# A change to a kernel

A Trainium2 kernel in raw Bass. Each change is traced through the code before it is run; then its result is given, and at the end why.

## The inputs

From the reference program:

~~~python
D_MODEL = 1024
BATCH = 1
SEQ = 512
DEPTH = 1
DEC_BATCH = 1
DEC_SEQ = 1024
PAST_LEN = 128
GRID_W = 64
N_Q_HEADS = 16
N_KV_HEADS = 4
HEAD_DIM = 64
Q_BLOCK = 128
ROPE_THETA = 10000.0
AXIS_DIM = HEAD_DIM // 2
Q_WIDTH = N_Q_HEADS * HEAD_DIM
KV_WIDTH = N_KV_HEADS * HEAD_DIM
SSM_WIDTH = 512
SSM_GROUP = 16
N_SSM_GROUPS = SSM_WIDTH // SSM_GROUP
SSM_STATE = 64
N_DIRECTIONS = 2
STEP_MIN = 1e-3
STEP_MAX = 1e-1
D_FF = 4 * D_MODEL
EPS = 1e-6
IN_WIDTH = Q_WIDTH + 2 * KV_WIDTH + SSM_WIDTH + 2 * D_MODEL
SPLIT_POINTS = (
    Q_WIDTH,
    Q_WIDTH + KV_WIDTH,
    Q_WIDTH + 2 * KV_WIDTH,
    Q_WIDTH + 2 * KV_WIDTH + SSM_WIDTH,
    Q_WIDTH + 2 * KV_WIDTH + SSM_WIDTH + D_MODEL,
)
kernel_name = "hybrid_gated_s5_axial_gqa_encoder"
_drawn_inputs = setup_inputs
def setup_inputs(seed: int = 0) -> dict:
    key = jax.random.key(seed)
    ks = jax.random.split(key, 24)
    f32 = jnp.float32
    def normal(k, shape, scale):
        return jax.random.normal(k, shape, f32) * scale
    n_idx = jnp.arange(SSM_STATE, dtype=f32)
    lam_shape = (DEPTH, N_DIRECTIONS, N_SSM_GROUPS, SSM_STATE)
    return {
        "x_prompt": jax.random.normal(ks[0], (BATCH, SEQ, D_MODEL), f32),
        "x_sample": jax.random.normal(ks[1], (DEC_BATCH, DEC_SEQ, D_MODEL), f32),
        "norm_mix": 1.0 + normal(ks[2], (DEPTH, D_MODEL), 0.02),
        "w_in": normal(ks[3], (DEPTH, D_MODEL, IN_WIDTH), D_MODEL ** -0.5),
        "q_norm": 1.0 + normal(ks[4], (DEPTH, HEAD_DIM), 0.02),
        "k_norm": 1.0 + normal(ks[5], (DEPTH, HEAD_DIM), 0.02),
        "w_attn_proj": normal(ks[6], (DEPTH, Q_WIDTH, D_MODEL), Q_WIDTH ** -0.5),
        "ssm_lambda_re": -0.5 + normal(ks[7], lam_shape, 0.01),
        "ssm_lambda_im": math.pi * n_idx + normal(ks[8], lam_shape, 0.01),
        "ssm_log_step": jax.random.uniform(ks[9], (DEPTH, N_DIRECTIONS, N_SSM_GROUPS), f32,
                                           math.log(STEP_MIN), math.log(STEP_MAX)),
        "ssm_b_re": normal(ks[10], (DEPTH, N_DIRECTIONS, N_SSM_GROUPS, SSM_STATE, SSM_GROUP), SSM_GROUP ** -0.5),
        "ssm_b_im": normal(ks[11], (DEPTH, N_DIRECTIONS, N_SSM_GROUPS, SSM_STATE, SSM_GROUP), SSM_GROUP ** -0.5),
        "ssm_c_re": normal(ks[12], (DEPTH, N_DIRECTIONS, N_SSM_GROUPS, SSM_GROUP, SSM_STATE), SSM_STATE ** -0.5),
        "ssm_c_im": normal(ks[13], (DEPTH, N_DIRECTIONS, N_SSM_GROUPS, SSM_GROUP, SSM_STATE), SSM_STATE ** -0.5),
        "ssm_d": normal(ks[14], (DEPTH, SSM_WIDTH), 1.0),
        "w_glu_a": normal(ks[15], (DEPTH, SSM_WIDTH, D_MODEL), SSM_WIDTH ** -0.5),
        "w_glu_b": normal(ks[16], (DEPTH, SSM_WIDTH, D_MODEL), SSM_WIDTH ** -0.5),
        "w_out": normal(ks[17], (DEPTH, D_MODEL, D_MODEL), D_MODEL ** -0.5),
        "norm_mlp": 1.0 + normal(ks[18], (DEPTH, D_MODEL), 0.02),
        "w_ff1": normal(ks[19], (DEPTH, D_MODEL, D_FF), D_MODEL ** -0.5),
        "w_ff2": normal(ks[20], (DEPTH, D_FF, D_MODEL), D_FF ** -0.5),
    }
def setup_inputs(seed=0):
    import zlib
    import numpy as np
    out = dict(_drawn_inputs(seed))
    spreads = {}
    factors = {'norm_mix': 8.0, 'q_norm': 8.0, 'k_norm': 8.0, 'ssm_lambda_re': 8.0, 'norm_mlp': 3.251}
    for name, (base, spread) in spreads.items():
        noise = np.random.default_rng([zlib.crc32(name.encode()), seed]).standard_normal(out[name].shape)
        drawn = base * np.exp(spread * noise) if base else spread * noise
        out[name] = __import__('jax').numpy.asarray(drawn.astype(out[name].dtype))
    for name, factor in factors.items():
        out[name] = (out[name] * factor).astype(out[name].dtype)
    return out
~~~

## The kernel

This version passes the check below. Parts that the changes do not touch are left out, as marked.

~~~python
import math
from dataclasses import dataclass
from contextlib import ExitStack
import numpy as np
import concourse.bass as bass
from concourse import mybir
ALU = mybir.AluOpType
ACT = mybir.ActivationFunctionType
AX = mybir.AxisListType
F32 = mybir.dt.float32
F32R = mybir.dt.float32r
F16 = mybir.dt.float16
BF16 = mybir.dt.bfloat16
P = 128
D_MODEL = 1024
D_FF = 4096
HEAD = 64
NQ, NKV = 16, 4
LEN_A, LEN_B = 512, 1024
TOK = LEN_A + LEN_B
BLK = 512
NBLK = TOK // BLK
# ... lines 23 to 26 left out
CHUNK = 8
GROUPS, GC, STATE = 32, 16, 64
# ... lines 29 to 43 left out
BATCH = 4
# ... lines 45 to 54 left out
KH = KD // 2
class Stores:
    def __init__(self, nc, ctx):
# ... lines 58 to 62 left out
        self.attention = [sem(f"stored_attention{s}") for s in range(2)]
# ... lines 64 to 81 left out
class Middle:
    def __init__(self, nc, ctx, st):
        sb = lambda name, shape, dt=F32: ctx.enter_context(nc.sbuf_tensor(name, shape, dt))
        sem = lambda name: ctx.enter_context(nc.semaphore(name))
        half = KD * BLK
        block = self.block = [sb(f"block{c}", [P, 2 * half], F32R) for c in range(NBLK)]
        self.x_hi, self.x_lo = ([b[:, i * half:(i + 1) * half].rearrange("p (k n) -> p k n", k=KD) for b in block]
                                for i in range(2))
        keys = NKV * TOK
        halfwords = [b[:].bitcast(F16) for b in block]
        self.k1, self.k2 = (halfwords[i][:, 0:keys].rearrange("p (h n) -> p h n", h=NKV) for i in range(2))
        place = lambda kv, i: halfwords[kv // 2][:, keys + (2 * (kv % 2) + i) * BLK:keys + (2 * (kv % 2) + i + 1) * BLK]
        self.q1, self.q2 = ([place(kv, i) for kv in range(NKV)] for i in range(2))
        first, second = f32(block[0])[:, half:half + 2 * LEN_A], f32(block[2])
        self.v_raw = [[t_of[:, t * n:(t + 1) * n] for t in range(2)] for t_of, n in ((first, LEN_A), (second, LEN_B))]
        self.nmax = [st.stage[1][:, 16 * s:16 * s + BLK // P // 2].bitcast(F16) for s in range(NKV)]
# ... lines 98 to 102 left out
        self.k_first_in = [sem(f"a_k_first_in{s}") for s in range(2)]
        self.k_head_in = sem("a_k_head_in")
        self.k_in = [sem(f"a_k_in{s}") for s in range(2)]
        self.v_in = sem("a_v_in")
        self.v_turned = sem("a_v_turned")
        self.q_in = [sem(f"a_q_in{s}") for s in range(NKV)]
        self.nmax_in = [sem(f"a_nmax_in{s}") for s in range(NKV)]
        self.ones_set = sem("a_ones_set")
        self.max_mm = sem("a_max_mm")
# ... lines 112 to 125 stand in the diff
    def turn_v(self, pe, bank, i):
        c, t = divmod(i, 2)
        raw = self.v_raw[0 if c == 0 else 1][t]
        for j in range(4):
            kt = j if c == 0 else 4 * (c - 1) + j
            mm = pe.transpose(bank[:, j * P:(j + 1) * P], raw[:, kt * P:(kt + 1) * P], self.ident[:])
# ... lines 132 to 141 stand in the diff
                     self.nmax[s][:]).then_inc(self.nmax_in[s], 16)
    def max_query(self, kv, j):
        return self.q1[kv].rearrange("d (p j) -> d j p", p=P)[:, j]
class Ahead:
    N_MIX = 6
    def __init__(self, nc, ctx, mid):
        sb = lambda name, shape, dt=F32: ctx.enter_context(nc.sbuf_tensor(name, shape, dt))
        sem = lambda name: ctx.enter_context(nc.semaphore(name))
        with nc.sbuf_tensor("a_v", [P, TOK // P, NKV, V_ROW + HEAD], F16) as self.v:
# ... lines 151 to 156 left out
        self.y_hi, self.y_lo = (sb(f"t_y_{n}", [P, 4, BLK], F32R) for n in ("hi", "lo"))
        self.block = mid.block
        halves = lambda b: [b[:, i * KD * BLK:(i + 1) * KD * BLK].rearrange("p (k n) -> p k n", k=KD) for i in range(2)]
        self.a_hi, self.a_lo = halves(mid.block[0]), halves(mid.block[1])
        self.h_hi, self.h_lo = halves(mid.block[2])
# ... lines 162 to 187 left out
    def load_first(self, sp, mix, c):
        t0, _, lo = self.chunk(c)
        sp.dma_start(f32(lo), mix[t0:t0 + 2, :, 0:BLK].rearrange("k p n -> p k n")).then_inc(self.first_in, 16)
    def high(self, act, c, k):
        _, hi, lo = self.chunk(c)
        act.wait_ge(self.first_in, 16 * self.N_MIX)
        half = act.activation(hi[:, k], f32(lo[:, k]), ACT.Copy)
        if k == 1:
            half.then_inc(self.mixhi_ready, 1)
    def low(self, dve, c, k):
        _, hi, lo = self.chunk(c)
        dve.wait_ge(self.mixhi_ready, c + 1)
        half = dve.tensor_tensor(lo[:, k], f32(lo[:, k]), f32(hi[:, k]), ALU.subtract)
        if k == 1:
            half.then_inc(self.mixlo_ready, 1)
def store_outputs(sp, mix_y, y, b_groups, done, chunk_toks=range(CHUNK)):
    for t in chunk_toks:
        for pos, k0, n in ((0, 0, CH_A), (LEN_A, CH_A, CH_B)):
            sp.dma_start(mix_y[:, b_groups, pos + t * n:pos + (t + 1) * n],
                         y[t * GC:(t + 1) * GC, :, k0:k0 + n]).then_inc(done, 16)
# ... lines 208 to 256 left out
def project(nc, block, st, sh, twice, x_t, w_in, gain, ones_d, qk_gain, head_mean_d, tables_d, lam_d, step_d, b_d, c_d, d_d,
            sign_d, ident_d, proj, roped):
    with ExitStack() as ctx:
# ... lines 260 to 270 left out
        r_words = [sb(f"p1_{n}", [P, 2, BLK]) for n in ("r_hi", "r_lo")]
        r_hi, r_lo = (t[:].rearrange("p s n -> p (s n)")[:, 0:BLK].bitcast(F16).rearrange("p (s n) -> p s n", s=2)
# ... lines 273 to 301 left out
        X_PARTS = ((0, 1, 3, 5, KD), (0, 2, 4, 6, KD), (0, 2, 4, 6, KD))
# ... lines 303 to 316 left out
        stored = st.u_v
# ... lines 318 to 330 left out
        hi_out = [sem(f"p1_hi_out{s}") for s in range(2)]
        lo_out = [sem(f"p1_lo_out{s}") for s in range(2)]
# ... lines 333 to 345 left out
        cols = lambda b: slice(b * BLK, (b + 1) * BLK)
# ... lines 347 to 373 left out
        def _(sp):
            def load_w(m, s):
                sp.dma_start(w_raw[s][:], w_in[m]).then_inc(w_in_s[s], 16)
            def load_x(b, j):
                k0, k1 = X_PARTS[b][j:j + 2]
                sp.dma_start(slots[b][:, k0:k1], x_t[b][:, k0:k1]).then_inc(x_in[b][j], 16)
# ... lines 380 to 405 left out
            wait_read(0, KD)
            sp.dma_start(sh.cc, c_d).then_inc(cc_in, 16)
# ... lines 408 to 415 stand in the diff
                        s = r // NBLK
                        sp.wait_ge(wlo_ready, 2 * i + (s + 3))
                        load_w(2 * i + (s + 4), s)
                    k = r - ROPE_LAG
                    if has(i, k, behind, own):
                        sp.wait_ge(qn_ready, 6 * i + (k + 1))
                        for p in range(2):
# ... lines 423 to 433 stand in the diff
                    sp.wait_ge(evicted, 6 * i + (6 + 3 * s + 3))
                    if i == QK_PAIRS:
                        sp.wait_ge(polar_ready, 5 + s)
                    sp.dma_start(proj[2 * i + s], stage[s][:]).then_inc(stored[s], 16)
            all_pairs(sp, pair)
            for s in range(2):
                sp.wait_ge(hi_out[s], 16 * (NQK // 2))
                sp.wait_ge(lo_out[s], 16 * (NQK // 2))
# ... lines 442 to 445 left out
        def _(act):
# ... lines 447 to 491 left out
            def pair(i, behind, own):
# ... lines 493 to 503 left out
                for r in range(6):
                    k = r - SUM_LAG
                    if has(i, k, behind, own):
                        act.wait_ge(sum_ready, 6 * i + (k + 1))
                        if not first or k >= 2:
                            act.wait_ge(hi_out[k % 2], 48 * i + 16 * (k // 2))
                        act.activation(r_hi[:, k % 2], qn[:, k % 2], ACT.Copy).then_inc(hi_ready, 1)
# ... lines 511 to 541 left out
        def _(pool):
# ... lines 543 to 557 left out
            both = lambda t: (t[:, 0], t[:, 1])
# ... lines 559 to 616 left out
        def _(dve):
# ... lines 618 to 680 left out
            def low_half(i, k):
                n = 6 * i
                dve.wait_ge(hi_ready, n + (k + 1))
                if not (is_first(i) and k < 2):
                    dve.wait_ge(lo_out[k % 2], 48 * i + 16 * (k // 2))
                dve.tensor_tensor(r_lo[:, k % 2], qn[:, k % 2], r_hi[:, k % 2],
                                  ALU.subtract).then_inc(lo_ready, 1)
            def cosine(i, k, kind):
                n, s, tok = 6 * i, k % 2, cols(k % 3)
# ... lines 690 to 697 left out
                dve.tensor_tensor(u, qn[:, s], table[:, 0, tok], ALU.mult).then_inc(cos_ready, 1)
            def sine_sum(i, k):
                n, s, tok = 6 * i, k % 2, cols(k % 3)
                dve.wait_ge(sw_in[s], 96 * i + (32 * (k // 2) + 32))
                dve.tensor_tensor(sw[:, s], sw[:, s], table[:, 1, tok], ALU.mult).then_inc(sin_ready, 1)
                dve.wait_ge(cos_ready, n + (k + 1))
                dve.wait_ge(sin_ready, n + (k + 1))
                dve.tensor_tensor(qn[:, s], stage[k % 6 // 3][:, tok], sw[:, s], ALU.add).then_inc(sum_ready, 1)
# ... lines 706 to 719 left out
            def pair(i, behind, own, kinds=(0, 0), rows=range(6)):
                first = is_first(i)
                for r in rows:
                    s, b = divmod(r, NBLK)
                    dve.wait_ge(summed, 6 * i + (r + 1))
                    if b == 0 and not own and not (isinstance(i, int) and i == QK_PAIRS):
                        dve.wait_ge(stored[s], 16 * i - 16 * QK_PAIRS)
# ... lines 727 to 843 left out
def gates_and_states(nc, block, st, sh, mid, ps, w_in, proj, mix, roped, lag_d, bw_d, done):
    with ExitStack() as ctx:
# ... lines 846 to 902 left out
        stored = st.gates
# ... lines 904 to 907 left out
        cols = lambda c: slice(c * BLK, (c + 1) * BLK)
# ... lines 909 to 925 left out
        def _(sp):
# ... lines 927 to 945 left out
            def load_rows(b):
                after = b.next()
                sp.wait_ge(in_ready, b.times(1, 1))
                for l in range(CHUNK):
                    rows = slice(l * GC, (l + 1) * GC)
                    sp.dma_start(lag_rows[rows], lag_d[l, :, group_slice(after)].rearrange(
                        "x g n -> x (g n)").unsqueeze(0).broadcast_to([GC, 2, W])).then_inc(rows_in.sem, 16)
# ... lines 953 to 958 left out
            for c in range(NBLK):
                sp.sem_inc(stored[c], 16)
            for c in range(NBLK):
# ... lines 962 to 966 left out
                sp.dma_start(proj[GA_T - 1][:, cols(c)], st.stage[1][:, cols(c)]).then_inc(st.u_v[1], 16)
            sp.wait_ge(st.u_v[1], N_UV + 16 * (NBLK - 1))
            def batch(b, first, last):
                def store_gate(r):
                    sp.wait_ge(evicted, b.times(GB, r + 3))
                    sp.dma_start(proj[b.times(2, GA_T + r // NBLK)][:, cols(r % NBLK)],
                                 gate[:, r % 2]).then_inc(stored[r % NBLK], 16)
# ... lines 974 to 988 left out
                if first:
                    load_w(1)
                    rows_out.wait(sp, 16 * (CHUNK + 2 * GROUPS // CHUNK))
# ... lines 992 to 1017 left out
        def _(act):
# ... lines 1019 to 1027 left out
            for s in range(2):
                act.wait_ge(done.hi_out[s], done.n_out)
                act.wait_ge(done.lo_out[s], done.n_out)
# ... lines 1031 to 1044 left out
            def batch(b, first, last):
                def evict(r):
                    act.wait_ge(summed, b.times(GB, r + 1))
                    act.wait_ge(stored[(r - 2) % NBLK], b.times(32, 16 * ((r + 1) // NBLK) + 16))
# ... lines 1049 to 1075 left out
            act.wait_ge(mid.ones_set, NKV)
# ... lines 1077 to 1083 left out
        def _(pool):
# ... lines 1085 to 1122 left out
            for s in range(2):
                pool.wait_ge(done.hi_out[s], done.n_out)
                pool.wait_ge(done.lo_out[s], done.n_out)
# ... lines 1126 to 1135 left out
            for kv in range(NKV):
                pool.wait_ge(summed, BATCHES * GB - 2 + kv // 2)
                pool.memset(mid.q2[kv][HEAD:P], 0.0).then_inc(mid.ones_set, 1)
            pool.memset(mid.k2[HEAD:P, :, 0:LEN_A], 1.0).then_inc(mid.ones_set, 1)
            pool.wait_ge(evicted, BATCHES * GB + 3)
            pool.wait_ge(mid.ones_set, NKV + 1)
        @block.vector
        def _(dve):
# ... lines 1144 to 1234 left out
            for s in range(2):
                dve.wait_ge(done.hi_out[s], done.n_out)
                dve.wait_ge(done.lo_out[s], done.n_out)
# ... lines 1238 to 1241 left out
            before = n_link[0]
# ... lines 1243 to 1255 left out
            for u_ in range(2):
                for j in range(4):
                    dve.wait_ge(mid.max_mm, 4 * u_ + j + 1)
# ... lines 1259 to 1262 left out
        def _(pe):
# ... lines 1264 to 1290 left out
            def batch(b, first, last):
# ... lines 1292 to 1310 left out
                for j in range(BATCH):
                    for x in range(2):
                        rows = in_w[:, x, j] if first else in_rows[x][:, j]
                        mm = pe.matmul(ps[:, S_BANK + j, x * NCH:(x + 1) * NCH], rows, u[b.par][:, j],
# ... lines 1315 to 1328 left out
                    mm.then_inc(t_done, 1)
                for r in (2, 3, 4):
                    gate_tile(b, r)
                gate_tile(b, 5, first_unit if last else None)
            def first_unit():
                pe.wait_ge(mid.k_head_in, 32)
# ... lines 1335 to 1341 stand in the diff
                    elif u_:
                        pe.wait_ge(mid.max_found, 2 + j - 1)
                    pe.matmul(ps[:, first_bank(u_, j)], mid.max_query(u_, j), mid.k1[:, u_, 0:LEN_A],
                              start=True, stop=True).then_inc(mid.max_mm, 1)
            all_batches(pe, batch)
            outputs(Batch(None, BATCHES - 1), range(BATCH // 2))
            pe.wait_ge(mid.k_first_in[0], 32)
            first_max(1)
            outputs(Batch(None, BATCHES - 1), range(BATCH // 2, BATCH))
            pe.wait_ge(mid.v_in, 32)
            pe.wait_ge(mid.max_found, 2 + 4)
            for i in range(2):
# ... lines 1354 to 1356 left out
def attention(nc, block, st, mid, fore, ps, proj, roped, mix_y, mix, mix_t, w_tail):
    with ExitStack() as ctx:
        sb = lambda name, shape, dt=F32: ctx.enter_context(nc.sbuf_tensor(name, shape, dt))
        sem = lambda name: ctx.enter_context(nc.semaphore(name))
        k1, k2, q1, q2, nmax = mid.k1, mid.k2, mid.q1, mid.q2, mid.nmax
        v = fore.v
        v1, v2 = v[:, :, :, 0:HEAD], v[:, :, :, V_ROW:]
        p32 = [sb(f"a_p32{s}", [P, BLK]) for s in range(QKP)]
        p_hi = [t[:].bitcast(BF16).rearrange("p (n half) -> p n half", half=2)[:, :, 1] for t in p32]
        p_lo = [sb(f"a_plo{s}", [P, BLK], F16) for s in range(QKP)]
# ... lines 1367 to 1369 left out
        k_first_in, k_in, ones_set = mid.k_first_in, mid.k_in, mid.ones_set
        v_turned = mid.v_turned
        q_in, nmax_in, max_mm, max_found = mid.q_in, mid.nmax_in, mid.max_mm, mid.max_found
        stored = st.attention
# ... lines 1374 to 1414 left out
        def v_part(table, sq, it, kv, kt):
            return table.get((kv, kt)) if sq is A and isinstance(it, int) and it == 0 else None
        def v_place(t, i):
            c, half = divmod(i, 2)
            return t[:, 4 * c:4 * c + 4, 2 * half:2 * half + 2]
# ... lines 1420 to 1424 left out
        def average(dve, u, s, t):
            bank = ps[:, O_BANK + s, 0:BLK // P * V_ROW].rearrange("p (j c) -> p j c", c=V_ROW)
            dve.reciprocal(inverse[:, s], bank[:, :, HEAD]).then_inc(summed_up, 1)
            dve.wait_ge(summed_up, u + 3)
            dve.tensor_tensor(by_query[t][:, :, s * HEAD:(s + 1) * HEAD], bank[:, :, 0:HEAD],
                              inverse[:, s].unsqueeze(2).broadcast_to([P, BLK // P, HEAD]),
# ... lines 1431 to 1440 left out
            return B if sq is A else None
        @block.sync
# ... lines 1443 to 1451 stand in the diff
            def beside(g, kv):
                if g % 2 == 0:
                    store_outputs(sp, mix_y, last_y, slice(GROUPS - BATCH, GROUPS), st.y, (2 * g + kv,))
                if g == 1:
                    sp.wait_ge(v_turned, 6)
                    mid.load_first_keys(sp, roped, k_first_in[1], slice(LEN_A, TOK), kv, kv + 1)
                elif g == 2:
                    mid.load_low_keys(sp, roped, 1, slice(LEN_A, TOK), kv, kv + 1)
                elif g == 3 and kv < 2:
                    fore.load_w(sp, w_tail, kv)
            def last_stage(g, kv):
                if g == 0 and kv == 0:
                    sp.wait_ge(pv_done, QKP + B.s0)
                    sp.wait_ge(v_turned, 6)
                    sp.wait_ge(st.y, 16 * 2 * CHUNK * (GROUPS // BATCH) + 16)
                    for s in range(2):
                        sp.wait_ge(stored[s], 32 * (NQ // 4))
                if g == 0 or kv < 2:
                    fore.load_first(sp, mix_t, kv if g == 0 else 4 + kv)
            for sq in SEQS:
                n_blk = sq.iters // 4
                for bi in range(n_blk):
                    blk = sq.blk0 + bi
                    def iteration(g, first_g, last_g):
                        it = g + 4 * bi
                        last = last_g and bi == n_blk - 1
                        for kv in range(NKV):
# ... lines 1479 to 1482 left out
                            if not last_g:
                                mid.load_q(sp, roped, kv, g + (4 * kv + 1), blk)
                            elif blk + 1 < NBLK:
                                mid.load_q(sp, roped, kv, 4 * kv, blk + 1)
                            before = pairs_before(sq, it, kv) - 1
                            if kv == 2:
                                store(before, 0, g, blk)
                            elif kv == 0 and not first_g:
                                store(before, 1, g + (2 * NKV - 1), blk)
                            elif kv == 0 and blk:
                                store(before, 1, 3 * NKV - 1, blk - 1)
                            if sq is A:
                                beside(g, kv)
                            elif bi == 0 and isinstance(g, int):
                                last_stage(g, kv)
                    iteration(0, True, False)
                    if sq is A:
                        iteration(1, False, False)
                        iteration(2, False, False)
                    else:
# ... lines 1503 to 1508 left out
        def _(pool):
            pool.memset(v[:, :, :, HEAD:V_ROW], 1.0).then_inc(ones_set, 1)
            pool.wait_ge(ones_set, NKV + 2)
            pool.memset(k2[HEAD:P, :, LEN_A:TOK], 1.0).then_inc(ones_set, 1)
            pool.wait_ge(ones_set, NKV + 3)
# ... lines 1514 to 1525 left out
            for n in range(4):
                four_steps(FIRST_B + 6 + n)
                part = slice(2 * n, 2 * n + 2)
# ... lines 1529 to 1536 left out
        def _(act):
# ... lines 1538 to 1542 left out
            act.wait_ge(summed_up, 1)
            for c in range(NBLK):
                act.wait_ge(st.gates[c], 16 * (2 * KD) + 16)
            def move(pair, t, before):
                act.wait_ge(turned, pair + 3)
                if not isinstance(before, int) or before:
                    act.wait_ge(stored[t], 32 * before)
                act.activation(o[t][:], ps[:, O_BANK + 1], ACT.Copy, scale=mid.v_unscale[:, t:t + 1]).then_inc(moved, 1)
            for sq in SEQS:
                def iteration(it, last):
                    for kv in range(NKV):
                        for kt in range(sq.n):
                            step = it * (4 * sq.n) + (sq.s0 + kv * sq.n + kt)
# ... lines 1556 to 1563 left out
                            if sq is B and isinstance(it, int) and it == 0 and (kv, kt) in W_HIGH:
                                n = W_HIGH[kv, kt]
                                part = slice(4 * n, 4 * n + 4)
# ... lines 1567 to 1641 left out
        def output(pe, sq, unit, pair, s, kt, step, quad):
# ... lines 1643 to 1648 left out
            rows = [slice(j * P, (j + 1) * P) for j in range(BLK // P)]
            out = [ps[:, O_BANK + s % 2, j * V_ROW:j * V_ROW + HEAD + 1] for j in range(BLK // P)]
            for j in range(BLK // P):
                pe.matmul(out[j], p_hi[kt % QKP][:, rows[j]], v[:, tile, s, 0:HEAD + 1], start=first and j == 0,
                          stop=False, skip_group_check=True)
                pe.matmul(out[j][:, 0:HEAD], p_hi[kt % QKP][:, rows[j]], v2[:, tile, s], start=False,
                          stop=False, skip_group_check=True)
            wait_plo(pe, quad, kt % QKP, False)
            for j in range(BLK // P):
                mm = pe.matmul(out[j], p_lo[kt % QKP][:, rows[j]], v[:, tile, s, 0:HEAD + 1], start=False,
# ... lines 1659 to 1661 left out
        def _(pe):
            pe.sem_inc(pv_done, QKP)
            pe.sem_inc(turned, 2)
            def max_part(sq, u, s, kt):
                per = sq.n // 4
                j, half = divmod(kt, per)
                if half == 0:
                    pe.wait_ge(max_found, 4 * u + (j - 1 if sq is A else j + 1))
                bank = MX_BANK + (j if sq is A else 2 * (j % 2) + half)
                key0 = (sq.kt0 + 4 * half) * P
                mm = pe.matmul(ps[:, bank], mid.max_query(s, j),
                               k1[:, s, key0:key0 + BLK], start=True, stop=True)
                if half == per - 1:
                    mm.then_inc(max_mm, 1)
            for n, sq in enumerate(SEQS):
                pe.wait_ge(k_in[n], (16, 32 + 16 * NKV)[n])
                pe.wait_ge(ones_set, (NKV + 1, NKV + 3)[n])
                def iteration(it, last):
                    for kv in range(NKV):
                        unit = it * 4 + (sq.u0 + kv)
                        ahead, s_ahead = unit + 2, (kv + 2) % 4
# ... lines 1683 to 1693 stand in the diff
                            pe.wait_ge(exp_done, step + 1)
                            if sq is A and isinstance(it, int) and it == 0 and kv == 0 and kt < 2:
                                pe.wait_ge(max_found, 2 + 4 + 3 + kt)
                            out = ps[:, ST_BANK + kt % 2]
                            keys = slice(tile * P, (tile + 1) * P)
                            pe.matmul(out, k1[:, kv, keys], q1[kv][:], start=True, stop=False)
                            pe.matmul(out, k2[:, kv, keys], q2[kv][:], start=False,
                                      stop=True).then_inc(scored, 1)
                            if sq is A and isinstance(it, int) and it == 0:
                                if kv == 0 and kt == LAG:
                                    pe.wait_ge(v2_ready, 1)
                                    pe.wait_ge(ones_set, NKV + 2)
                                if kv == 1 and kt == LAG:
                                    pe.wait_ge(v2_ready, 2)
                                if kv >= 2 and kt < 2:
                                    pe.wait_ge(v2_ready, 2 * kv - 1 + kt)
                            if sq is A and isinstance(it, int) and it == 0 and kv == 0 and kt == 0:
                                pe.wait_ge(mid.y_ready, GROUPS // BATCH + 1)
                            if sq_ahead:
                                for part in range(sq_ahead.n // sq.n):
                                    max_part(sq_ahead, ahead, s_ahead, kt * (sq_ahead.n // sq.n) + part)
                            i = v_part(V_TURN, sq, it, kv, kt)
                            if i is not None:
                                pe.wait_ge(k_in[1], 32)
# ... lines 1718 to 1725 left out
                            elif isinstance(it, int) and it == 0 and kv == 0:
# ... lines 1727 to 1751 left out
LATER = [(0, 0), (0, 1), (1, 0), (1, 1), (2, 0), (2, 1), (3, 0), (3, 1), (3, 2), (4, 0), (4, 1), (4, 2), (4, 3), (5, 0),
# ... lines 1753 to 1806 left out
def tail(nc, block, st, fore, twice, ps, mix, proj, x1_d, normed_d, quart_d, x_t, w_tail, gain, ones_d, y_t,
         mid, last_unit):
    with ExitStack() as ctx, ExitStack() as merge_ctx:
# ... lines 1810 to 1838 left out
        place = [{(c, kt, i): early[12 * kt + 2 * c + i] for c in range(6) for kt in range(KH) for i in range(2)}, {}]
# ... lines 1840 to 1865 left out
        halves = lambda t: [t[0][:, 0:KH], t[0][:, KH:KD], t[1][:, 0:KH], t[1][:, KH:KD]]
# ... lines 1867 to 1870 left out
        LAST_BANK, LAST_PAIR, t_last = 3, NBLK * NQ // 2 - 1, 1
# ... lines 1872 to 1979 left out
        sb_of = lambda it: it.half * 2 * FF_GROUPS + it.n
# ... lines 1981 to 1983 left out
        for i, it in enumerate(f2_items):
            for j in range(2):
                bank, cell = f2_bank(sb_of(it), it.d, j), (it.half, *cell_of(it, j))
# ... lines 1987 to 1989 left out
        def _(sp):
# ... lines 1991 to 2001 left out
                sp.dma_start(g_raw[s][:], gates[s][:, :, 0:BLK]).then_inc(g_in[s], 16)
            next_w(0, 1, 1)
            def last_store():
                sp.wait_ge(fore.moved, LAST_PAIR + 2)
                sp.dma_start(ones[:], ones_d).then_inc(const_in, 16)
                for half in range(2):
                    sp.dma_start(mix[0:8].rearrange("t p n -> (t p) n").rearrange("(h d) n -> h d n", d=HEAD)
                                 [NQ - 1 - NKV * (1 - half)][:, TOK - BLK:TOK],
                                 fore.o[t_last][half * HEAD:(half + 1) * HEAD]).then_inc(st.attention[t_last], 16)
            def mix_chunk(b, c):
                s = c % 2
                if c < 2:
                    sp.wait_ge(sg_ready, b * KD + 1)
                else:
                    sp.wait_ge(mixlo_ready, b * N_MIX + c - 1)
                if c < N_MIX:
                    t0 = chunk(c)[0]
                    sp.dma_start(g_raw[s][:], mix[t0:t0 + 2, :, blk_of(b)].rearrange(
# ... lines 2020 to 2026 left out
            def load_unit(r):
# ... lines 2028 to 2031 left out
                elif r > 3:
# ... lines 2033 to 2068 left out
            def load_later(i):
# ... lines 2070 to 2078 left out
                sp.dma_start(f32(place[1][d, kt, 1]), quart_d[kt, QUARTERS.index(d)]).then_inc(later_in[i % 4].sem, 16)
# ... lines 2080 to 2082 left out
            for b in range(NBLK):
                for m in range(KD):
# ... lines 2085 to 2090 left out
                    elif m == 0:
                        store_x1(b - 1, KD // 2 - 1)
                    elif m >= 4:
# ... lines 2094 to 2105 left out
                        hn_out.wait(sp, 16 * 4 * LAST)
                        load_stage(0)
                next_w(b, S_2, 0)
                if b < LAST:
                    for s in range(2):
                        sp.wait_ge(st.attention[s], 32 * (NQ * NBLK // 4))
                    mix_chunk(b + 1, 0)
                for m in range(KD):
                    if m + 1 < KD:
                        next_w(b, S_2 + m + 1, (m + 1) % 2)
                    elif b < LAST:
# ... lines 2117 to 2120 left out
                    elif m == 0:
# ... lines 2122 to 2125 left out
                    elif m in (1, 3):
                        stage_free(m // 2)
                        load_stage(m // 2 + 2)
                    elif m >= KD - 2:
# ... lines 2130 to 2173 left out
        def _(pool):
# ... lines 2175 to 2180 left out
            for t in range(END):
                if t in feed.first_lows:
                    kt = t - feed.first_lows[0]
                    hi, lo = (place[0][T4, kt, k] for k in range(2))
                    mixed_hi.wait(pool, 6 * KH + kt + 1)
                    pool.tensor_tensor(lo, part(kt, T4), f32(hi), ALU.subtract).then_inc(lo_pool.sem, 1)
                if t in feed.late_lows:
                    i = feed.late_lows[t]
                    hi, lo = (place[1][*LATER[i], k] for k in range(2))
                    mixed_hi.wait(pool, 28 + i + 1)
                    pool.tensor_tensor(lo, f32(lo), f32(hi), ALU.subtract).then_inc(lo_pool.sem, 1)
# ... lines 2192 to 2195 left out
        def _(act):
# ... lines 2197 to 2206 left out
            def f_high(t):
# ... lines 2208 to 2214 left out
                elif d == A22:
# ... lines 2216 to 2219 left out
            def mix_high(kt, c):
# ... lines 2221 to 2224 left out
                act.activation(place[0][c, kt, 0], part(kt, c), ACT.Copy).then_inc(mixed_hi.sem, 1)
            def later_high(i):
                hi, lo = (place[1][*LATER[i], k] for k in range(2))
                later_in[i % 4].wait(act, 16 * (i // 4 + 1))
                act.activation(hi, f32(lo), ACT.Copy).then_inc(mixed_hi.sem, 1)
# ... lines 2230 to 2234 left out
            for b in range(NBLK):
                if b == 0:
                    act.preload_act_table(ACT.Sigmoid)
                for m in range(KD):
                    s, mm = m % 2, b * KD + m
                    if mm == 1:
                        act.wait_ge(fore.turned, LAST_PAIR + 3)
                        act.wait_ge(st.attention[t_last], 32 * (LAST_PAIR // 2))
                        act.activation(fore.o[t_last], ps[:, LAST_BANK], ACT.Copy,
                                       scale=mid.v_unscale[:, t_last:t_last + 1]).then_inc(fore.moved, 1)
                    if (b, m) != (0, 0):
                        w_high(b, 2 * m + 2, 0)
                    if b and m == 0:
# ... lines 2248 to 2347 left out
        def _(dve):
# ... lines 2349 to 2354 left out
            def mix_low(b, c, src):
                _, hi, lo = chunk(c)
                dve.wait_ge(mixhi_ready, b * N_MIX + c + 1)
                dve.tensor_tensor(lo, src, f32(hi), ALU.subtract).then_inc(mixlo_ready, 1)
# ... lines 2359 to 2402 left out
            def later_low(i):
                hi, lo = (place[1][*LATER[i], k] for k in range(2))
                mixed_hi.wait(dve, 28 + i + 1)
                dve.tensor_tensor(lo, f32(lo), f32(hi), ALU.subtract).then_inc(mixed_lo.sem, 1)
# ... lines 2407 to 2433 left out
            def evict(t, j):
                it, i = feed.items[t], feed.f2_before[t]
                m, c = cell_of(it, j)
                if it.n < 2 and it.d == 0 and j == 0:
                    x1f_in[it.n].wait(dve, 32 * (it.half + 1))
# ... lines 2439 to 2572 left out
        def _(pe):
# ... lines 2574 to 2614 left out
            for t in range(END):
# ... lines 2616 to 2618 left out
                if it.kind == "f1":
# ... lines 2620 to 2643 left out
                    for k in range(KH):
                        out, last = ps[:, bank, 0:QN], k == KH - 1
                        x_hi, x_lo = place[it.half][d, k, 0], place[it.half][d, k, 1]
# ... lines 2647 to 2653 left out
                else:
                    i, d, sb = feed.f2_before[t], it.d, sb_of(it)
                    pairs = [it.half * FF_PAIRS + 2 * (it.n // 2) + r for r in range(2)]
# ... lines 2657 to 2674 left out
                                           skip_group_check=True)
                        mm.then_inc(f2_done, 1)
# ... lines 2677 to 2683 stand in the diff
    quart_d = scratch("quarters_scratch", [KD // 2, 7, P, HALF // 2])
    with ExitStack() as sems:
        st = Stores(nc, sems)
# ... lines 2687 to 2689 left out
        mid = Middle(nc, mids, st)
        shared = sems.enter_context(ExitStack())
        sh = Shared(nc, shared, mid)
        with nc.Block() as block:
            done = project(nc, block, st, sh, twice, ap["x_t"], ap["w_in_t"], ap["norm_mix_t"], ap["model_mean"],
                           ap["qk_gain"], ap["head_mean"], ap["rope"], ap["lam"], ap["log_step"], ap["ssm_b"],
                           ap["ssm_c"], ap["ssm_d_t"], ap["direction"], ap["identity"], proj, roped)
            banks = bank_use.enter_context(nc.psum_tensor("banks", [P, 8, BLK], F32))
            gates_and_states(nc, block, st, sh, mid, banks, ap["w_in_t"], proj, mix, roped, lag_d, bw_d, done)
            shared.close()
            fore = Ahead(nc, mids, mid)
            last_unit = attention(nc, block, st, mid, fore, banks, proj, roped, by_channel(mix[8:12]),
                                     mix[0:8].rearrange("t p n -> (t p) n").rearrange("(h d) n -> h d n", d=HEAD),
                                     mix, ap["w_tail_t"])
            tail(nc, block, st, fore, twice, banks, mix, proj, x1_d, normed_d, quart_d, ap["x_t"],
# ... lines 2705 to 2770 left out
~~~

## The check

Each version is built for the chip and then run in the instruction-level simulator with its race detector on. The run must end, and the outputs must be finite and agree with the reference within bounds. A version can fail by a data race, a semaphore race, a deadlock, NaN or inf, wrong values, a read of memory that it has not written, or a refusal by the build. The simulator fills memory that was never written with NaN and refuses most reads of bytes that still belong to an earlier tile.

## Change 1, to the kernel above

~~~diff
--- before.py
+++ after.py
@@ -112,14 +112,14 @@
         self.max_found = sem("a_max_found")
         self.exp_done = sem("a_exp_done")
         self.y_ready = sem("s_y_ready")
-    def load_first_keys(self, sp, roped, landed, tok, h0, h1):
-        for rows in (0, HEAD):
+    def load_first_keys(self, sp, roped, landed, tok, h0, h1, halves=(0, HEAD)):
+        for rows in halves:
             sp.dma_start(self.k1[rows:rows + HEAD, h0:h1, tok],
-                         roped[0, NQ + h0:NQ + h1, :, tok].rearrange("h d n -> d h n")
+                         roped[NQ + h0:NQ + h1, 0, :, tok].rearrange("h d n -> d h n")
                          ).then_inc(landed, 16)
     def load_low_keys(self, sp, roped, n, tok, h0, h1):
         sp.dma_start(self.k2[0:HEAD, h0:h1, tok],
-                     roped[1, NQ + h0:NQ + h1, :, tok].rearrange("h d n -> d h n")).then_inc(self.k_in[n], 16)
+                     roped[NQ + h0:NQ + h1, 1, :, tok].rearrange("h d n -> d h n")).then_inc(self.k_in[n], 16)
     def load_v(self, sp, proj, n, tok):
         for t in range(2):
             sp.dma_start(self.v_raw[n][t], proj[V_T + t][:, tok]).then_inc((self.v_in, self.k_in[1])[n], 16)
@@ -132,10 +132,9 @@
         mm.then_inc(self.v_turned, 1)
     def load_q(self, sp, roped, kv, head, blk):
         tok = bass.ds(blk * BLK, BLK)
-        hi, lo = roped[0][head][:, tok], roped[1][head][:, tok]
-        sp.dma_start(self.q1[kv][0:HEAD], hi).then_inc(self.q_in[kv], 16)
-        sp.dma_start(self.q1[kv][HEAD:P], lo).then_inc(self.q_in[kv], 16)
-        sp.dma_start(self.q2[kv][0:HEAD], hi).then_inc(self.q_in[kv], 16)
+        both = roped[head].rearrange("t d n -> (t d) n")
+        sp.dma_start(self.q1[kv], both[:, tok]).then_inc(self.q_in[kv], 16)
+        sp.dma_start(self.q2[kv][0:HEAD], both[0:HEAD, tok]).then_inc(self.q_in[kv], 16)
     def place_max(self, eng, u, s):
         eng.wait_ge(self.max_found, 4 * u + (2 + BLK // P))
         eng.dma_start(self.q2[s][HEAD:HEAD + 1].rearrange("o (p j) -> o p j", p=P),
@@ -408,8 +407,7 @@
             def place(i, k):
                 t = k + 6 if k < 0 else k
                 head = 4 * i + (2 * (t // NBLK) - (4 if k < 0 else 0))
-                return bass.ds(head * HEAD, P), cols(t % NBLK)
-            rows_of = lambda l: roped[l].rearrange("h d n -> (h d) n")
+                return bass.ds(head, 2), cols(t % NBLK)
             def pair(i, behind, own):
                 for r in range(6):
                     if r % NBLK == 2 and not is_last(i):
@@ -423,11 +421,11 @@
                             sp.dma_start(sw[p::2, k % 2], qn[1 - p::2, k % 2]).then_inc(sw_in[k % 2], 16)
                     k = r - SUM_LAG
                     if has(i, k, behind, own):
-                        rows, tok = place(i, k)
+                        heads, tok = place(i, k)
                         sp.wait_ge(hi_ready, 6 * i + (k + 1))
-                        sp.dma_start(rows_of(0)[rows, tok], r_hi[:, k % 2]).then_inc(hi_out[k % 2], 16)
+                        sp.dma_start(roped[heads, 0, :, tok], r_hi[:, k % 2]).then_inc(hi_out[k % 2], 16)
                         sp.wait_ge(lo_ready, 6 * i + (k + 1))
-                        sp.dma_start(rows_of(1)[rows, tok], r_lo[:, k % 2]).then_inc(lo_out[k % 2], 16)
+                        sp.dma_start(roped[heads, 1, :, tok], r_lo[:, k % 2]).then_inc(lo_out[k % 2], 16)
                 if behind and not own:
                     sp.dma_start(bb_in, b_d).then_inc(b_in, 16)
                 for s in range(1 if is_last(i) else 2) if not own else ():
@@ -1335,7 +1333,7 @@
                 pe.wait_ge(resp_ready, BATCHES)
                 first_max(0)
             def first_max(u_):
-                pe.wait_ge(mid.q_in[u_], 48)
+                pe.wait_ge(mid.q_in[u_], 32)
                 for j in range(4):
                     if u_ and j < 2:
                         pe.wait_ge(evicted, BATCHES * GB + 2)
@@ -1443,9 +1441,8 @@
         def _(sp):
             def store(pair, t, head, blk):
                 sp.wait_ge(moved, pair + 2)
-                for half in range(2):
-                    sp.dma_start(mix[head + NKV * half][:, bass.ds(blk * BLK, BLK)],
-                                 o[t][half * HEAD:(half + 1) * HEAD]).then_inc(stored[t], 16)
+                sp.dma_start(mix[bass.ds(head, 2, NKV), :, bass.ds(blk * BLK, BLK)],
+                             o[t][:]).then_inc(stored[t], 16)
             last_y = st.stage[1][:, BATCH * NCH:2 * BATCH * NCH].rearrange("p (g k) -> p g k", g=BATCH)
             mid.load_v(sp, proj, 1, slice(LEN_A, TOK))
             sp.wait_ge(mid.y_ready, GROUPS // BATCH + 1)
@@ -1683,11 +1680,11 @@
                         sq_ahead = next_seq(sq, last, kv)
                         n_of = lambda k: it + (sq.u0 // 4 + 1 + (1 if k >= NKV else 0))
                         pe.wait_ge(nmax_in[kv], n_of(kv) * 16)
-                        pe.wait_ge(q_in[kv], n_of(kv) * 48)
+                        pe.wait_ge(q_in[kv], n_of(kv) * 32)
                         if sq_ahead is not sq and sq_ahead:
                             pe.wait_ge(k_first_in[1], 32 * NKV)
                         if sq_ahead:
-                            pe.wait_ge(q_in[s_ahead], n_of(kv + 2) * 48)
+                            pe.wait_ge(q_in[s_ahead], n_of(kv + 2) * 32)
                         for kt in range(sq.n):
                             step = it * (4 * sq.n) + (sq.s0 + kv * sq.n + kt)
                             tile = sq.kt0 + kt
@@ -2677,7 +2674,7 @@
 def encoder_layer(nc, ap, y_t):
     scratch = lambda name, shape: nc.dram_tensor(name, shape, F32).ap()
     proj = scratch("proj_scratch", [PROJ_T, P, TOK])
-    roped = nc.dram_tensor("roped_scratch", [2, NQ + NKV, HEAD, TOK], F16).ap()
+    roped = nc.dram_tensor("roped_scratch", [NQ + NKV, 2, HEAD, TOK], F16).ap()
     mix = scratch("mix_scratch", [12, P, TOK])
     x1_d, normed_d = scratch("x1_scratch", [KD, P, TOK]), scratch("normed_scratch", [KD, P, TOK])
     lag_d, bw_d = scratch("lags_scratch", [CHUNK, 2, GROUPS, P]), scratch("inputs_scratch", [GC, 2, GROUPS, P])
~~~

### Trace

1. Hunks in order.
 - `load_first_keys` gains `halves=(0, HEAD)`. It and `load_low_keys` index `roped` as `[head, half, dim, tok]`; k1, k2, `landed`, `k_in`.
 - `load_q`: three DMAs become two; q1 (128 rows), q2 rows 0..63, `q_in[kv]`.
 - `place` gives `bass.ds(head, 2)` and `rows_of` is removed.
 - The roped stores write `roped[heads, 0 or 1, :, tok]` from r_hi and r_lo; `hi_out`, `lo_out`.
 - `first_max`: wait on `mid.q_in[u_]` goes 48 to 32.
 - Attention `store`: two DMAs become one with `bass.ds(head, 2, NKV)`; `o[t]`, `mix`, `stored[t]`.
 - PE waits on `q_in`: 48 to 32 per load, twice.
 - `roped_scratch` shape: `[2, NQ + NKV, HEAD, TOK]` to `[NQ + NKV, 2, HEAD, TOK]`.

2. Key loads. The default `halves` is the old tuple, so each call still issues two DMAs and adds 32 to `landed`. `pe.wait_ge(mid.k_head_in, 32)` and `pe.wait_ge(k_first_in[1], 32 * NKV)` = 128 are met as before: four kv calls with g == 1 give 4 x 32. `roped[NQ + h0:NQ + h1, 0, :, tok]` has shape [h, 64, n], and the rearrange gives [64, h, n], the shape of the k1 slice. The low half uses index 1. Both match the new tensor.

3. `load_q`. Does q1 still hold high in rows 0..63 and low in 64..127? `roped[head]` is [2, 64, 1536]. "t d n -> (t d) n" merges strides 64*1536 and 1536, which are contiguous, giving 128 rows with t = 0 first. Rows 0..63 are high and 64..127 low, as the two old DMAs placed them. q2[0:HEAD] takes `both[0:HEAD]`, the high half. The value layout closes.

4. `q_in` counts. One load adds 2 x 16 = 32. `first_max(0)` and `first_max(1)` wait for 32, the whole first load. In sequence A, it = 0, u0 = 0 fits `n_of(0)` = 1: wait 32. For kv = 2, `n_of(4)` = 2: wait 64, two loads. Later counts scale alike. Every printed `q_in` wait carries 32, and only a full count passes, which is what the Trainium skill's DMA page asks for. Closed for the printed lines.

5. Roped stores. `place(0, 0)` gives head 0 and tok columns 0..511; k = 3 gives head 2; a lag k = -1 has t = 5 and head 4i + 2 - 4. The old row start head*64 with 128 rows is exactly heads head and head + 1. The new destination is [2, 64, 512] from a source [128, 512]; element order is head, dim, token on both sides. Could differing ranks be refused? `place_max`, in the passing code, moves `self.nmax[s][:]`, shape [128, 4], into `q2[...]` viewed as [1, 128, 4], so equal rank is not required there. Each store still adds 16 to `hi_out[k % 2]` or `lo_out[k % 2]`; three per parity per pair gives 48, and `48 * i + 16 * (k // 2)` in act and dve holds.

6. Attention store, data. `mix` in `attention` is the [16, 64, TOK] view. `bass.ds(head, 2, NKV)` names heads head and head + 4, matching the old `head + NKV * half`. Source rows 0..63 go to the first and 64..127 to the second. For the carried store, head = 3 * NKV - 1 = 11 names 11 and 15, both inside 16. How the builder bounds a stepped slice is not printed; the elements themselves are in range.

7. Attention store, semaphore. Old: two DMAs, so 32 on `stored[t]` per pair. New: one DMA, 16. `stored = st.attention`. Do the consumers follow? None of these is in the diff:
 - `move`: `act.wait_ge(stored[t], 32 * before)`.
 - `last_stage`: `sp.wait_ge(stored[s], 32 * (NQ // 4))` = 128.
 - tail act: `act.wait_ge(st.attention[t_last], 32 * (LAST_PAIR // 2))` = 32 * 11 = 352.
 - tail sp: `sp.wait_ge(st.attention[s], 32 * (NQ * NBLK // 4))` = 384.

8. Could a start credit cover this? In the old code, LAST_PAIR = 3 * 16 // 2 - 1 = 23 with slot 1. Earlier stores on slot 1 are pairs 1, 3, ..., 21: 11 stores, 352 at 32 each, exactly the wait. The tail's 384 is 12 stores of 32. So the constants fit a semaphore that starts at zero with 32 per store. With 16 per store the eleven give 176.

9. Run the first trips. Pair 0 uses o[0], before = 0: `not isinstance(before, int) or before` is false, so no wait. ACT moves, sp stores, `stored[0]` = 16. Pair 1 on o[1] likewise gives `stored[1]` = 16. Pair 2 reuses o[0] with one earlier store (the call giving `before` is left out, but the totals in step 8 fix one per store): ACT waits for `stored[0]` >= 32, and it stands at 16.

10. Can anything else raise it? The next store on slot 0 is pair 2, behind `sp.wait_ge(moved, pair + 2)`, which needs ACT's move of pair 2. ACT is stopped before that move. `last_store` adds 2 x 16 but only to slot 1, in the tail, and itself waits for `fore.moved`. ACT therefore never moves pair 2, and sp never stores it. A middle trip would not change this: each slot's count grows at half the required rate.

11. Would an earlier fault come first? Up to this point q, k and roped are ordered by the counts of steps 2 to 5, and no printed wait was weakened below its writes. The unmatched wait is too high, not too low, so it cannot open a race.

12. Weighing: the roped relayout and q loads close. The halved increment on `stored[t]` against unchanged multiples of 32 is certain on every schedule, at pair 2 of the first attention block. The residual doubt is whether the builder takes the strided `bass.ds` or the rank difference. The forecast is a hang in attention, with ACT waiting for 32 on a semaphore stuck at 16.

Verdict before the run: it deadlocks (chance of passing: 3 in 100).

### Result

The version deadlocked.

~~~text
DeadlockException: Deadlock detected!
simulate(): machine quiescent with 22 timeline(s) still parked — deadlock:
  Core 0: ACT waits for SP, SP waits for ACT.
  The program has branches, so an instruction said to be still to come may never run.
  Core 0: ACT is stuck at I-6646 (Activation, kernel.py:1547): stored_attention0 (Sem107) is 16 and must be >= 32. 
~~~

## Trying a fix

Steps 7 and 9: Sem107 `stored_attention0` stands at 16 from pair 0's merged store, while `move` at line 1547 asks 32 for pair 2. All four consumers need 16 per store, and the tail's unmerged `last_store` must become one DMA to match.

~~~diff
--- before.py
+++ after.py
@@ -1463,5 +1463,5 @@
                     sp.wait_ge(st.y, 16 * 2 * CHUNK * (GROUPS // BATCH) + 16)
                     for s in range(2):
-                        sp.wait_ge(stored[s], 32 * (NQ // 4))
+                            sp.wait_ge(stored[s], 16 * (NQ // 4))
                 if g == 0 or kv < 2:
                     fore.load_first(sp, mix_t, kv if g == 0 else 4 + kv)
@@ -1544,5 +1544,5 @@
                 act.wait_ge(turned, pair + 3)
                 if not isinstance(before, int) or before:
-                    act.wait_ge(stored[t], 32 * before)
+                    act.wait_ge(stored[t], 16 * before)
                 act.activation(o[t][:], ps[:, O_BANK + 1], ACT.Copy, scale=mid.v_unscale[:, t:t + 1]).then_inc(moved, 1)
             for sq in SEQS:
@@ -2002,8 +2002,7 @@
                 sp.wait_ge(fore.moved, LAST_PAIR + 2)
                 sp.dma_start(ones[:], ones_d).then_inc(const_in, 16)
-                for half in range(2):
-                    sp.dma_start(mix[0:8].rearrange("t p n -> (t p) n").rearrange("(h d) n -> h d n", d=HEAD)
-                                 [NQ - 1 - NKV * (1 - half)][:, TOK - BLK:TOK],
-                                 fore.o[t_last][half * HEAD:(half + 1) * HEAD]).then_inc(st.attention[t_last], 16)
+                sp.dma_start(mix[0:8].rearrange("t p n -> (t p) n").rearrange("(h d) n -> h d n", d=HEAD)
+                             [bass.ds(NQ - 1 - NKV, 2, NKV), :, TOK - BLK:TOK],
+                             fore.o[t_last][:]).then_inc(st.attention[t_last], 16)
             def mix_chunk(b, c):
                 s = c % 2
@@ -2106,5 +2105,5 @@
                 if b < LAST:
                     for s in range(2):
-                        sp.wait_ge(st.attention[s], 32 * (NQ * NBLK // 4))
+                        sp.wait_ge(st.attention[s], 16 * (NQ * NBLK // 4))
                     mix_chunk(b + 1, 0)
                 for m in range(KD):
@@ -2237,5 +2236,5 @@
                     if mm == 1:
                         act.wait_ge(fore.turned, LAST_PAIR + 3)
-                        act.wait_ge(st.attention[t_last], 32 * (LAST_PAIR // 2))
+                        act.wait_ge(st.attention[t_last], 16 * (LAST_PAIR // 2))
                         act.activation(fore.o[t_last], ps[:, LAST_BANK], ACT.Copy,
                                        scale=mid.v_unscale[:, t_last:t_last + 1]).then_inc(fore.moved, 1)
~~~

Each store now adds 16, and the waits ask for 16 per store: 64 after sequence A, 176 before the last move, 192 on both slots at the end. The merged last store names heads 11 and 15, as the attention store already does. The residual risk is a consumer in left-out lines or a second fault that the hang hid. Chance of passing: 88 in 100.

The patched version passed the check.

The run confirms the five hunks together in the simulator. The patch cures the fault and keeps the merge. No hunk was tested alone. In the cause, "must become one DMA" is too strong: `last_store` could keep two DMAs if the tail's slot 1 wait asked for 176 + 32 = 208. With two DMAs and 192, that wait would not cover both.

## Why change 1 failed

The deciding rule comes from the code: on a semaphore that starts at zero and is raised by stores alone, a wait that stands for a number of stores must ask for the sum of what those stores add. Before the change, two DMAs of 16 per pair matched the factor 32 in each wait. A chip would be harmed too. The Trainium skill's page on debugging hangs lists an unsatisfiable semaphore wait as a cause of hangs. No chip run is shown.

The trace in hindsight. The forecast was right. Steps 7, 9 and 10 decided it and hold: the single increment per pair, the first wait that it cannot meet, and the closed cycle. Step 9 rested on the left-out call that supplies `before`; the message confirms the value 1. The doubt in steps 6 and 12 about the stepped `bass.ds` and the differing ranks is settled: the version built, and the count shows that a store completed. The patched version also passed with the `q_in` counts of step 4 and the new layout of `roped`, so those hold in the simulator through to the end.

To carry over. When several DMAs on one semaphore are merged into one, or one is split, list every wait on that semaphore, under its aliases and in later phases too, and recompute each count from what the transfers before it now add. Look as well for other stores on it that were not changed.
